# A change to a kernel

A Trainium2 kernel in raw Bass. Each change is traced through the code before it is run; then its result is given, and at the end why.

## The inputs

From the reference program:

~~~python
D_MODEL = 1024
BATCH = 1
SEQ = 256
DEPTH = 2
HEAD_DIM = 64
BLOCK = 128
SWA_Q_HEADS = 8
SWA_KV_HEADS = 2
SWA_GROUP = SWA_Q_HEADS // SWA_KV_HEADS
SWA_WINDOW = 128
SB_HEADS = 8
ROPE_THETA = 10000.0
SWA_WIDTH = SWA_Q_HEADS * HEAD_DIM
SWA_KV_WIDTH = SWA_KV_HEADS * HEAD_DIM
SB_WIDTH = SB_HEADS * HEAD_DIM
N_BRANCHES = 2
OFF_K_SWA = SWA_WIDTH
OFF_V_SWA = OFF_K_SWA + SWA_KV_WIDTH
OFF_Q_SB = OFF_V_SWA + SWA_KV_WIDTH
OFF_K_SB = OFF_Q_SB + SB_WIDTH
OFF_V_SB = OFF_K_SB + SB_WIDTH
OFF_GATE_SWA = OFF_V_SB + SB_WIDTH
OFF_GATE_SB = OFF_GATE_SWA + D_MODEL
IN_COLS = OFF_GATE_SB + D_MODEL
IN_SPLITS = (OFF_K_SWA, OFF_V_SWA, OFF_Q_SB, OFF_K_SB, OFF_V_SB, OFF_GATE_SWA, OFF_GATE_SB)
PEER_HEADS = 8
PEER_NKEYS = 128
PEER_EXPERTS = PEER_NKEYS * PEER_NKEYS
PEER_TOPK = 16
PEER_QDIM = 256
PEER_HALF = PEER_QDIM // 2
PEER_CHUNK = 128
N_MOD = 6
NORM_EPS = 1e-6
NEG_INF = -1e30
kernel_name = "hybrid_swa_stickbreak_peer_adaln"
_drawn_inputs = setup_inputs
def setup_inputs(seed: int = 0) -> dict:
    key = jax.random.key(seed)
    ks = jax.random.split(key, 20)
    f32 = jnp.float32
    d = D_MODEL
    x = jax.random.normal(ks[0], (BATCH, SEQ, d), f32)
    c = jax.random.normal(ks[1], (BATCH, d), f32)
    offsets = jax.random.randint(ks[2], (BATCH, 1), 0, 512, dtype=jnp.int32)
    positions = (offsets + jnp.arange(SEQ, dtype=jnp.int32)[None, :]).astype(jnp.int32)
    ada_w = jax.random.normal(ks[3], (DEPTH, d, N_MOD * d), f32) * d ** -0.5
    ada_b = jax.random.normal(ks[4], (DEPTH, N_MOD * d), f32) * 0.02
    norm1_g = 1.0 + 0.02 * jax.random.normal(ks[5], (DEPTH, d), f32)
    w_in = jax.random.normal(ks[6], (DEPTH, d, IN_COLS), f32) * d ** -0.5
    swa_sinks = jax.random.normal(ks[7], (DEPTH, SWA_Q_HEADS), f32) * 0.5
    w_branch_swa = jax.random.normal(ks[8], (DEPTH, SWA_WIDTH, d), f32) * SWA_WIDTH ** -0.5
    w_branch_sb = jax.random.normal(ks[9], (DEPTH, SB_WIDTH, d), f32) * SB_WIDTH ** -0.5
    w_out = jax.random.normal(ks[10], (DEPTH, d, d), f32) * d ** -0.5
    norm2_g = 1.0 + 0.02 * jax.random.normal(ks[11], (DEPTH, d), f32)
    peer_wq = jax.random.normal(ks[12], (DEPTH, d, PEER_HEADS * PEER_QDIM), f32) * d ** -0.5
    peer_subkeys = jax.random.normal(ks[13], (DEPTH, PEER_HEADS, 2, PEER_NKEYS, PEER_HALF), f32) * PEER_HALF ** -0.5
    peer_u = jax.random.normal(ks[14], (DEPTH, PEER_EXPERTS, d), f32) * d ** -0.5
    peer_v = jax.random.normal(ks[15], (DEPTH, PEER_EXPERTS, d), f32) * PEER_HEADS ** -0.5
    final_g = 1.0 + 0.02 * jax.random.normal(ks[16], (d,), f32)
    return {"x": x, "c": c, "positions": positions, "ada_w": ada_w, "ada_b": ada_b,
            "norm1_g": norm1_g, "w_in": w_in, "swa_sinks": swa_sinks,
            "w_branch_swa": w_branch_swa, "w_branch_sb": w_branch_sb, "w_out": w_out,
            "norm2_g": norm2_g, "peer_wq": peer_wq, "peer_subkeys": peer_subkeys,
            "peer_u": peer_u, "peer_v": peer_v, "final_g": final_g}
def setup_inputs(seed=0):
    import zlib
    import numpy as np
    out = dict(_drawn_inputs(seed))
    spreads = {}
    factors = {'swa_sinks': 5.8, 'final_g': 2.815}
    for name, (base, spread) in spreads.items():
        noise = np.random.default_rng([zlib.crc32(name.encode()), seed]).standard_normal(out[name].shape)
        drawn = base * np.exp(spread * noise) if base else spread * noise
        out[name] = __import__('jax').numpy.asarray(drawn.astype(out[name].dtype))
    for name, factor in factors.items():
        out[name] = (out[name] * factor).astype(out[name].dtype)
    return out
~~~

## The kernel

This version passes the check below. Parts that the changes do not touch are left out, as marked.

~~~python
from contextlib import ExitStack
import numpy as np
import concourse.bass as bass
from concourse import mybir
F32 = mybir.dt.float32
F32R = mybir.dt.float32r
BF16 = mybir.dt.bfloat16
I32 = mybir.dt.int32
U32 = mybir.dt.uint32
ACT = mybir.ActivationFunctionType
ALU = mybir.AluOpType
AX = mybir.AxisListType
P = 128
D = 1024
KD = D // P
T = 256
TT = T // P
HD = 64
CH = KD * P
RAW = 4
W = 4
AHEAD = 3
POOL_LOW = 2
N_QA, N_V, N_QB, N_G, N_BR, N_OUT, N_WQ = 5, 5, 8, 16, 8, 8, 16
SPLITS = N_QA + N_V + N_QB + N_G + N_BR + N_OUT
CHUNKS = SPLITS + N_WQ
LOWS = 3
N_ADA, N_ADA1 = 48, 16
N_ADA2 = N_ADA - N_ADA1
ADA_FIRST = (0, 1, 2, 3, 4, 7, 9)
ADA_HEADS = len(ADA_FIRST)
ADA_STEPS = tuple(range(24))
ADA_BR = (1, 3, 5)
ADA_OUT = ADA_HEADS + len(ADA_STEPS) + len(ADA_BR)
ADA_WQ = (0, 0)
# ... lines 36 to 44 stand in the diff
M_QA = 0
M_V = M_QA + N_QA
M_QB = M_V + N_V
M_G = M_QB + N_QB
M_BR = M_G + N_G
M_OUT = M_BR + N_BR
M_WQ = M_OUT + N_OUT
assert ADA_OUT + N_OUT + len(ADA_WQ) + 4 == N_ADA
assert N_QA == N_V and RAW == W and SPLITS % 2 == 0 and M_V % 2 == 1
E_QA = 0
E_V = E_QA + N_QA
E_QB = E_V + N_V
E_WQ = E_QB + N_QB + N_G
E_SK = E_WQ + N_WQ
EVACS = E_SK
assert EVACS % 2 == 0
HALF = 64
PAIRS = 8
SWA = 4
BLOCKS = ((0, P), (P, 384))
UNITS = 16
PICKS = 16
SLOTS = UNITS * PICKS
# ... lines 68 to 78 stand in the diff
ROW = 2 * D
EXPERTS = 128 * 128
SHORT = [(n, n + 2) for n in range(SLOTS - PICKS, SLOTS - 2, 2)] + [(SLOTS - 2, SLOTS - 1), (SLOTS - 1, SLOTS)]
GROUP_OF = [(n, n + GROUP) for n in range(0, SLOTS - PICKS, GROUP)] + SHORT
GROUPS = len(GROUP_OF)
EARLY = SLOTS // TT + 16
SIG_STEPS = (21, 22, 23)
C_ID, C_TRI, C_ROT = 0, 128, 256
C_SWB = 384
C_SBB = C_SWB + 384
C_ONE = C_SBB + 384
C_IOTA = C_ONE + P
C_MISC = C_IOTA + 128
NCONST = C_MISC + 4
B_QK = 0
B_VT = B_QK + 13 * T
B_GT = B_VT + TT * 640
B_Y = B_GT + 16 * T
B_MG = B_Y + KD * T
B_AT = B_MG + KD * T
RU = 8
B_SQ = B_GT
PARK_AT = (0, CH, ROW, ROW + CH, 6 * ROW, 6 * ROW + CH, 7 * ROW, 7 * ROW + CH, 6 * ROW - CH)
PARKED = len(PARK_AT)
M_PARK = M_WQ + 4
STREAMED = CHUNKS - PARKED
B_ADA0 = B_SQ + 8 * T
B_H = B_Y
HB = HALF * T
B_QP = RING_BIG * ROW
QP = 4
B_SKV = B_QP + QP * T
B_Q = B_SKV + 16 * 256
B_SUB = 2 * HB - 16 * P
B_RMS = B_SUB - T
B_ADA = B_RMS - SA * CH
K_CUT, K_VAL, K_CAND, K_CCUT, K_REC, K_BEST8, K_POS = 0, 128, 160, 416, 672, 736, 752
assert K_CCUT == K_CAND + 256
K_BEST = 768
K_RECS = K_BEST + 256
K_PRES = K_RECS + 64
K_EXP = K_PRES + 32
K_SUM = K_EXP + 256
Q_DIAG = B_Q
Q_IDX = Q_DIAG + DIAGS * P
Q_DOT = Q_IDX + SLOTS
Q_ACT = Q_DOT + SLOTS
Q_NEG = Q_ACT + SLOTS
B_TK = Q_NEG + UNITS
B_CACT = max(B_AT + RU * 4 * 384, B_TK + K_SUM + 32)
B_SMALL = B_CACT + D
assert B_SMALL + 184 <= B_ADA
assert PARK_AT[3] + CH <= B_GT and PARK_AT[8] >= B_H + KD * T and 8 * ROW <= B_QP
assert 2 * ROW + ROW <= B_H and B_SQ + KD * T <= 4 * ROW <= B_H < 6 * ROW
assert B_MG + 14 * CH <= B_CACT and B_ADA0 + 2 * CH <= B_Y and B_CACT + D <= B_ADA and 2 * CH == ROW
B_YT0 = B_QP
# ... lines 135 to 144 left out
def constants():
# ... lines 146 to 149 left out
    for d in range(P):
        lo = d % HD < HD // 2
        c[d + HD // 2 if lo else d - HD // 2, C_ROT + d] = -1.0 if lo else 1.0
# ... lines 153 to 156 left out
    before = np.where(a[:, None] < a[None, :], 0.0, NEG)
# ... lines 158 to 167 left out
def build(nc, depth, consts, stream, ada, ada_pairs, subkeys, params, xT, cB, pos, final_g, pairs, outT):
    with ExitStack() as ctx:
# ... lines 170 to 203 left out
        acc_free = sem("acc_free")
# ... lines 205 to 242 left out
        row_in = [sem(f"row_in{r}") for r in range(RING)]
# ... lines 244 to 296 left out
        def row(L, n):
            r = SLOT_OF[n]
# ... lines 299 to 320 left out
        def nth(L, per_layer, k, i=0, per=0):
            return L * per_layer + i * per + k
        def ada_columns(L):
            return N_ADA if L + 1 < depth else N_ADA2
        def split(L, m, part, lo, hi):
            return wsp[:, nth(L, SPLITS, m) % W, part, lo:hi]
        def rows_landed(eng, L, n):
            uses = USES[SLOT_OF[n]]
            eng.wait_ge(row_in[SLOT_OF[n]], nth(L, len(uses) * 16, (uses.index(n) + 1) * 16))
# ... lines 330 to 345 left out
        def act_high(act, L, m, i=0):
# ... lines 347 to 350 left out
        def dve_low(dve, L, m, i=0):
# ... lines 352 to 356 left out
        def chunk_split(pe, L, m, i=0):
            pe.wait_ge(split_done, nth(L, SPLITS, m + 1, i, 4))
        def chunk_used(eng, L, m, i=0):
            eng.wait_ge(chunk_done, nth(L, SPLITS, W + m + 1, i, 4))
        TERMS = ((0, 1), (1, 0), (0, 0))
        def product(pe, out, m, k0=0, k1=KD, L=None, source=None, last=False):
            mm = None
            for k in range(k0, k1):
                if source is not None:
                    pe.wait_ge(src_done, nth(L, LOWS * KD, source * KD + k + 1))
                for n, (a, b) in enumerate(TERMS):
# ... lines 368 to 374 left out
        def _(sp):
# ... lines 376 to 381 left out
            def load_next(L, m):
# ... lines 383 to 387 left out
                else:
                    sp.wait_ge(wq_done, nth(L, N_WQ, before - M_WQ + 1))
# ... lines 390 to 411 left out
            for L in range(depth):
# ... lines 413 to 422 left out
                if L + 1 < depth:
# ... lines 424 to 427 left out
                    rows_landed(sp, L, SLOTS - 1)
# ... lines 429 to 438 left out
        def _(pe):
# ... lines 440 to 447 left out
            def ssq_half(L, t):
                for k in range(KD):
                    if t == 0 and k == 0:
                        pe.wait_ge(sq0_done, L + 1)
                    elif t == 1 and k % 4 == 0:
                        pe.wait_ge(sq1_done, 2 * L + k // 4 + 1)
                    mm = pe.matmul(yac[:, 1, t * P:(t + 1) * P], ones, col(B_SQT + k * P, P),
                                   start=(k == 0), stop=(k == KD - 1))
                mm.then_inc(ssq_done if t == 1 else ssq0_done, 1)
            def turn(L, t, source):
                for k in range(KD):
                    if t == 0 and k == 0:
                        pe.wait_ge(y0tok_taken, L + 1)
                    elif t == 1 and k % 4 == 0:
                        pe.wait_ge(ytok_taken[k // 4], L + 1)
                    mm = pe.transpose(pg[:, k // 4, k % 4 * P:(k % 4 + 1) * P], col(source + k * P, P), ident)
                    if t == 1 and k % 4 == 3:
                        mm.then_inc(yT_done, 1)
                if t == 0:
                    mm.then_inc(y0T_done, 1)
            def by_features(L, m, e, i=0, source=None):
                pe.wait_ge(acc_free, nth(L, EVACS, e + 1, i, 4))
# ... lines 470 to 472 left out
            def first_two(L, m, e, source):
                outs = [acc[:, (e + c) % 2, 0:T] for c in range(2)]
                for c in range(2):
                    pe.wait_ge(acc_free, nth(L, EVACS, e + c + 1))
                    chunk_split(pe, L, m + c)
                    for k in range(KD):
                        if c == 0:
                            pe.wait_ge(src_hi, nth(L, 4 * KD, source * KD + k + 1))
                        for n, a in enumerate((1, 0)):
# ... lines 482 to 490 left out
            def rotate(L, n):
                c = n if n < 4 else 12
                pe.wait_ge(acc_free, nth(L, EVACS, E_QA + n + 3))
# ... lines 494 to 496 left out
            def v_by_tokens(L, j):
# ... lines 498 to 500 left out
                for t in range(TT):
                    pe.wait_ge(acc_free, nth(L, EVACS, e + t + 1))
                    for k in range(KD):
                        for n, (a, b) in enumerate(TERMS):
# ... lines 505 to 511 left out
            def v_transposed(L):
                pe.wait_ge(acc_free, nth(L, EVACS, E_V + 3))
# ... lines 514 to 516 left out
            def pair_scores(L, p):
# ... lines 518 to 521 left out
                if p >= SWA:
                    pe.wait_ge(acc_free, nth(L, EVACS, E_QB + (p - SWA) * 2 + 1 + 3))
                for lo, hi in ((0, P), (P, 384)) if p < SWA else ((0, T), (T, 384)):
                    for a in range(2):
                        b = HD * a
                        if p < SWA:
                            q, k = qk(p), qk(12)
                            rows, cols = q[b:b + HD, 0:P] if lo == 0 else q[b:b + HD, P:T], k[b:b + HD, 0:hi - lo]
                        else:
                            q, k = qk(p), qk(4 + p)
                            rows, cols = (k[b:b + HD, 0:P], q[b:b + HD, 0:T]) if lo == 0 else (k[b:b + HD, P:T], q[b:b + HD, P:T])
                        mm = pe.matmul(pg[:, a, lo:hi], rows, cols, start=True, stop=True)
                mm.then_inc(sc_done, 1)
            def pair_middle(L, p):
# ... lines 536 to 538 left out
                elif p <= SWA:
# ... lines 540 to 553 left out
            def pair_values(L, p):
# ... lines 555 to 557 left out
                if p == SWA:
                    pe.wait_ge(acc_free, nth(L, EVACS, E_V + N_V + 2))
# ... lines 560 to 572 left out
            def query_chunk(L, c):
                e = E_WQ + c
                pe.wait_ge(acc_free, nth(L, EVACS, e + 1))
                raw_landed(pe, L, M_WQ + c)
                query(L, c, acc[:, e % 2, 0:T], 0, T).then_inc(wq_done, 1)
            def query_first(L):
                pe.wait_ge(acc_free, nth(L, EVACS, E_WQ + 2))
# ... lines 580 to 595 left out
            def h2_by_tokens(t):
                out = pg if t == 0 else acc
                for k in range(KD):
                    mm = pe.transpose(out[:, k // 4, k % 4 * P:(k % 4 + 1) * P], col(B_H + k * T + t * P, P), ident)
                mm.then_inc(h2tok_done, 1)
            def head_subkeys(L, h):
                pe.wait_ge(acc_free, nth(L, EVACS, E_WQ + 2 * h + 1 + 3))
                if h >= 2:
                    pe.wait_ge(sk_taken, nth(L, 8, h - 1))
                out = yac[:, 2 + h % 2, :]
                for t in range(0 if h else 1, TT):
                    for p in range(2):
                        mm = pe.matmul(out[:, (2 * t + p) * P:(2 * t + p + 1) * P],
                                       col(B_QP + (2 * h + p) % QP * T + t * P, P),
                                       col(B_SUB + (2 * h + p) * P, P), start=True, stop=True)
                mm.then_inc(sk_done, 1)
            def add_pick(L, n):
                t = n // (SLOTS // TT)
                pe.wait_ge(diag_done, nth(L, SLOTS, n + 1))
                for w in range(2):
                    mm = pe.matmul(yac[:, 2 * t + w, :], diag(n), row(L, n)[:, D + w * 512:D + (w + 1) * 512],
                                   start=(n % (SLOTS // TT) == 0), stop=(n % (SLOTS // TT) == SLOTS // TT - 1))
                    if n == SLOTS - 1 and w == 0:
                        mm.then_inc(half_done, 1)
                mm.then_inc(slot_done, 1)
            pe.wait_ge(con_in, 32)
            for L in range(depth):
                if L == 0:
                    ssq(1)
                first_two(L, M_QA, E_QA, 0)
                for c in range(2, N_QA):
                    by_features(L, M_QA + c, E_QA + c)
                by_features(L, M_V, E_V)
                rotate(L, 0)
                rotate(L, 1)
                for j in range(2):
                    v_by_tokens(L, j)
                    rotate(L, 2 + 2 * j)
                    if j == 0:
                        rotate(L, 3)
                        v_transposed(L)
                for s in range(N_QB + N_G):
                    by_features(L, M_QB + s, E_QB + s)
                    if s % 2 == 0 and s // 2 < PAIRS:
                        pair_scores(L, s // 2)
                    if s % 2 == 1 and 0 <= (s - 3) // 2 < PAIRS:
                        pair_middle(L, (s - 3) // 2)
                    if s % 2 == 0 and 0 <= (s - 6) // 2 < PAIRS:
                        pair_values(L, (s - 6) // 2)
                for i in range(N_BR // 4):
                    for c in range(4):
                        chunk_split(pe, L, M_BR + c, i)
                        pe.wait_ge(pg_free, nth(L, N_BR + N_OUT, c + 1, i, 4))
                        first = None if c or i else 1
                        last = 4 * i + c == N_BR - 1
                        product(pe, pg[:, c % 2, 0:T], nth(0, 0, M_BR + c, i, 4), 0, 4, L, first, last)
                        product(pe, pg[:, c % 2, T:2 * T], nth(0, 0, M_BR + c, i, 4), 4, 8, L, first,
                                last).then_inc(chunk_done, 1)
                for i in range(N_OUT // 4):
                    for c in range(4):
                        chunk_split(pe, L, M_OUT + c, i)
                        pe.wait_ge(pg_free, nth(L, N_BR + N_OUT, N_BR + c + 1, i, 4))
                        product(pe, pg[:, c % 2, 0:T], M_OUT + c, L=L,
                                source=None if c else 2).then_inc(chunk_done, 1)
                        k = 4 * i + c - 2
                        if k >= 0:
# ... lines 662 to 690 stand in the diff
        def _(act):
            a = Steps(act, act_step)
            act.sem_inc(acc_free, 2)
            nc_act = nc.scalar
            def squares(k0, k1):
                for k in range(k0, k1):
                    nc_act.activation(col(B_SQ + k * T, T), x[:, k * T:(k + 1) * T], ACT.Square).then_inc(sq_done, 1)
            def inverse_root(t0, t1):
                a.link(nc_act.activation(rms[:, t0:t1], yac[:, 1, t0:t1], ACT.Ln, bias=eps, scale=1.0 / D))
                return nc_act.activation(rms[:, t0:t1], rms[:, t0:t1], ACT.Exp, scale=-0.5)
            def root(norm):
                if norm == 1:
                    act.preload_act_table_set("natural_log_exp_and_others")
                act.wait_ge(ssq_done, norm)
                inverse_root(0 if norm % 2 == 0 or norm == 1 else P, T).then_inc(rms_done, 1)
            def modulated(L, w):
                for k in range(KD):
                    act.wait_ge(xn_done, nth(L, 2 * KD, w * KD + k + 1))
                    out = col(B_H + k * T, T) if w else hs[:, 0, k * T:(k + 1) * T]
                    nc_act.activation(out, col(B_H + k * T, T), ACT.Identity,
                                      bias=mod[:, 24 * w + k:24 * w + k + 1]).then_inc(src_hi, 1)
            def out_square(L, c):
                act.wait_ge(pg_free, nth(L, N_BR + N_OUT, 2 + N_BR + c + 1))
                squares(c, c + 1)
            def store(L, m, e, dst, i=0):
                chunk_used(act, L, m, i)
                nc_act.activation(dst, acc[:, e % 2, 0:T], ACT.Copy).then_inc(acc_free, 1)
            def query_store(L, c):
                act.wait_ge(wq_done, nth(L, N_WQ, c + 1))
                nc_act.activation(col(B_QP + c % QP * T, T), acc[:, (E_WQ + c) % 2, 0:T],
                                  ACT.Copy).then_inc(acc_free, 1)
            def query_first_store(L):
                pair_of = col(B_QP, 2 * T).rearrange("p (c t) -> p c t", t=T)
                act.wait_ge(q0_done, L + 1)
                nc_act.activation(pair_of[:, :, 0:P], acc[:, 0:2, 0:P], ACT.Copy).then_inc(q0_taken, 1)
                act.wait_ge(sk0_done, L + 1)
                nc_act.activation(col(B_SKV, 256), yac[:, 2, 0:256], ACT.Copy).then_inc(sk0_taken, 1)
                act.wait_ge(wq_done, nth(L, N_WQ, 2))
                nc_act.activation(pair_of[:, :, P:T], acc[:, 0:2, P:T], ACT.Copy).then_inc(acc_free, 2)
            def v_store(L, j, t):
                if t == 0:
                    act.wait_ge(v0_done, nth(L, 2, j + 1))
                else:
                    chunk_used(act, L, M_V + 2 + 2 * j)
                nc_act.activation(vtok(t)[:, P + 2 * P * j:P + 2 * P * (j + 1)],
                                  acc[:, (E_V + 1 + 2 * j + t) % 2, 0:2 * P], ACT.Copy).then_inc(acc_free, 1)
            def gate_sigmoid(L, c):
                act.wait_ge(acc_free, nth(L, EVACS, E_QB + N_QB + N_BR + c + 1 + 2))
                both = col(B_GT, 16 * T).rearrange("p (b c t) -> p b (c t)", b=2, t=T)[:, :, c * T:(c + 1) * T]
                nc_act.activation(both, both, ACT.Sigmoid).then_inc(sig_done, 1)
            def pair_a1(L, p):
                act.wait_ge(d1_done, nth(L, PAIRS, p + 1))
                s = st[:, p % 4, :]
                if p < SWA:
                    for b, (lo, hi) in enumerate(BLOCKS):
                        for w in range(2):
                            n = 2 * b + w
                            nc_act.activation(pair(p, 1)[:, w, lo:hi], pair(p, 0)[:, w, lo:hi], ACT.Exp,
# ... lines 749 to 764 left out
            def store_subkeys(L, h):
                act.wait_ge(sk_done, nth(L, 8, h + 1))
                if h == 0:
                    nc_act.activation(col(B_SKV + 8 * 256, 256), yac[:, 2, 256:512], ACT.Copy).then_inc(sk_taken, 1)
                    return
                both = col(B_SKV, 16 * 256).rearrange("p (t c) -> p t c", t=TT)[:, :, h * 256:(h + 1) * 256]
                nc_act.activation(both, yac[:, 2 + h % 2, :].rearrange("p (t c) -> p t c", t=TT),
                                  ACT.Copy).then_inc(sk_taken, 1)
# ... lines 773 to 777 left out
            def pick_gelu(L, g):
                act.wait_ge(dot_done, nth(L, GROUPS, g + 1))
                n, end = GROUP_OF[g]
                nc_act.activation(col(Q_ACT + n, end - n), col(Q_DOT + n, end - n),
                                  ACT.Gelu).then_inc(gelu_done, 1)
            def pick_diag(L, g):
                act.wait_ge(weight_done, nth(L, GROUPS, g + 1))
                for n in range(*GROUP_OF[g]):
                    if n >= DIAGS:
                        act.wait_ge(slot_done, nth(L, SLOTS, n - DIAGS + 1))
                    nc_act.activation(diag(n), ident, ACT.Copy, scale=col(Q_ACT + n)).then_inc(diag_done, 1)
# ... lines 789 to 793 left out
            for L in range(depth):
# ... lines 795 to 813 left out
                    v_store(L, j, 0)
                    v_store(L, j, 1)
                    act_high(act, L, M_V + 2 + 2 * j + AHEAD)
                    if j == 0:
                        act_high(act, L, M_V + 3 + AHEAD)
                act.preload_act_table_set("natural_log_exp_and_others")
                for s in range(N_QB + N_G + 1):
                    if s < N_QB + N_G:
                        act_high(act, L, M_QB + s + AHEAD)
                    else:
                        for k in range(KD):
                            if k < KD - 1:
                                act.wait_ge(hs_read, nth(L, 2 * (KD - 1), k + 1))
                            else:
                                chunk_used(act, L, M_G + N_G - 1)
                            act.wait_ge(y_taken, nth(L, PAIRS, k + 1))
                            nc_act.activation(hs[:, 0, k * T:(k + 1) * T], col(B_Y + k * T, T),
                                              ACT.Copy).then_inc(src_hi, 1)
                    if 1 <= s:
                        c = s - 1
                        dst = qk((8 if c % 2 else 4) + c // 2) if c < N_QB else col(B_GT + (c - N_QB) * T, T)
                        store(L, M_QB + c, E_QB + c, dst)
                    if s % 2 == 0 and 0 <= (s - 2) // 2 < PAIRS:
                        pair_a1(L, (s - 2) // 2)
                    if s % 2 == 0 and 0 <= (s - 4) // 2 < PAIRS:
                        pair_a2(L, (s - 4) // 2)
                    for c, step in enumerate(SIG_STEPS):
                        if step == s:
                            if c == 0:
                                act.preload_act_table(ACT.Sigmoid)
                            gate_sigmoid(L, c)
                a.clear()
                for i in range(N_BR // 4):
                    for c in range(4):
                        if 4 * i + c >= len(SIG_STEPS):
                            gate_sigmoid(L, 4 * i + c)
                        act_high(act, L, M_BR + c + AHEAD, i)
                for k in range(KD):
                    if k < KD - 1:
                        act.wait_ge(hs_read, nth(L, 2 * (KD - 1), KD - 1 + k + 1))
                    else:
                        chunk_used(act, L, M_BR + N_BR - 1)
                    act.wait_ge(pg_free, nth(L, N_BR + N_OUT, 2 + k + 1))
                    nc_act.activation(hs[:, 0, k * T:(k + 1) * T], col(B_MG + k * T, T),
                                      ACT.Copy).then_inc(src_hi, 1)
                act.preload_act_table_set("natural_log_exp_and_others")
                for c in range(N_OUT):
                    if M_OUT + c + AHEAD < SPLITS:
                        act_high(act, L, M_OUT + c + AHEAD)
                    if c:
                        out_square(L, c - 1)
                out_square(L, N_OUT - 1)
                root(nth(L, 2, 2))
# ... lines 867 to 891 stand in the diff
                    if g == EARLY // GROUP + 4:
                        act.wait_ge(x0_taken, L + 1)
                        nc_act.activation(col(B_SQT, KD * P).rearrange("p (k t) -> p k t", t=P),
                                          token_half(x[:, :], 0), ACT.Square).then_inc(sq0_done, 1)
                    if L + 1 < depth and GROUP_OF[g][1] == SLOTS - 6:
                        act.wait_ge(slot_done, nth(L, SLOTS, max(USES[RING_BIG][-1], USES[RING_BIG + 1][-1]) + 1))
                        act_high(act, L + 1, 0)
                        act_high(act, L + 1, 1)
                    if g == EARLY // GROUP + 8:
                        act.preload_act_table_set("natural_log_exp_and_others")
                        act.wait_ge(ssq0_done, L + 1)
                        inverse_root(0, P).then_inc(rms0_done, 1)
                    if g % 4 == 0 and g // 4 + 1 < UNITS:
                        pick_exp(L, g // 4 + 1)
                act.preload_act_table_set("natural_log_exp_and_others")
                act.wait_ge(half_done, L + 1)
                nc_act.activation(col(B_YT1, D // 2), yac[:, 2, :], ACT.Copy).then_inc(ytok_taken[0], 1)
                for w in range(2):
                    act.wait_ge(x1_taken, 2 * L + w + 1)
                    nc_act.activation(col(B_SQT + w * 4 * P, 4 * P).rearrange("p (k t) -> p k t", t=P),
                                      token_half(x[:, :], 1, 4 * w, 4 * w + 4), ACT.Square).then_inc(sq1_done, 1)
                a.clear()
            root(2 * depth + 1)
        @block.vector
        def _(dve):
            v = nc.vector
            d = Steps(dve, dve_step)
            dve.sem_inc(pg_free, 2)
            def final_half(t, dst, signal):
                for k in range(KD):
                    ins = v.scalar_tensor_tensor(col(dst + k * P, P), x[:, k * T + t * P:k * T + (t + 1) * P],
                                                 fg[:, k:k + 1], rms[:, t * P:(t + 1) * P], ALU.mult, ALU.mult)
                    if t == 1 or k == KD - 1:
                        ins.then_inc(signal, 1)
            def normalised(norm, gain, low=None):
                if norm == 1:
                    dve.wait_ge(mod_ready, 1)
                dve.wait_ge(rms_done, norm)
                for k in range(KD):
                    v.scalar_tensor_tensor(col(B_H + k * T, T), x[:, k * T:(k + 1) * T], gain[:, k:k + 1], rms,
                                           ALU.mult, ALU.mult).then_inc(xn_done, 1)
                if low:
                    for k in range(KD):
                        low(k)
            def source(L, s, w):
                def low(k):
                    dve.wait_ge(src_hi, nth(L, 4 * KD, s * KD + k + 1))
                    v.scalar_tensor_tensor(hs[:, 1, k * T:(k + 1) * T], col(B_H + k * T, T),
                                           mod[:, 24 * w + k:24 * w + k + 1],
                                           hs[:, 0, k * T:(k + 1) * T].bitcast(F32),
                                           ALU.add, ALU.subtract).then_inc(src_done, 1)
                normalised(nth(L, 2, w + 1), gs[:, w * KD:(w + 1) * KD], low)
            def source_low(L, s, src):
# ... lines 945 to 964 left out
            def pair_d1(L, p):
                dve.wait_ge(sc_done, nth(L, PAIRS, p + 1))
                z, s = pg[:, :, 0:384], st[:, p % 4, :]
                if p < SWA:
                    d.link(v.scalar_tensor_tensor(pair(p, 0), z, HD ** -0.5, both(con[:, C_SWB:C_SWB + 384]),
                                                  ALU.mult, ALU.add))
                    for b, (lo, hi) in enumerate(BLOCKS):
                        d.mark(v.tensor_reduce(s[:, 2 * b:2 * b + 2], pair(p, 0)[:, :, lo:hi], AX.X, ALU.max))
# ... lines 973 to 980 left out
            def pair_d2(L, p):
                dve.wait_ge(a1_done, nth(L, PAIRS, p + 1))
                s = st[:, p % 4, :]
                if p < SWA:
                    d.link(v.tensor_tensor(s[:, 16:20], s[:, 8:12], s[:, 12:16], ALU.add))
                    d.link(v.reciprocal(s[:, 20:24], s[:, 16:20]))
                    for b, (lo, hi) in enumerate(BLOCKS):
                        w = pair(p, 1)[:, :, lo:hi]
                        ins = v.tensor_tensor(w, w, s[:, 20 + 2 * b:22 + 2 * b].unsqueeze(2).to_broadcast(
                            [P, 2, hi - lo]), ALU.mult)
# ... lines 991 to 1000 left out
            def top8(values, best, index):
                d.link(v.max(best, values))
                return v.max_index(index, best, values)
            def top16(values, cut, best, index):
                d.mark(top8(values, best[:, 0:8], index[:, 0:8]))
                d.link(v.match_replace(cut, best[:, 0:8], values, LOWEST))
                d.link(top8(cut, best[:, 8:16], index[:, 8:16]))
            def scores_in(L, h):
                if h == 0:
                    dve.wait_ge(sk0_taken, L + 1)
                else:
                    dve.wait_ge(sk_taken, nth(L, 8, h + 1))
# ... lines 1013 to 1066 left out
            def topk_part(L, i, part):
                if part < 2:
                    subkey_topk(i, part)
                elif i == 0:
                    first_eight(L) if part == 2 else second_eight(L)
                elif part == 2:
                    pair_topk(i)
                else:
                    topk_record(L, i)
# ... lines 1076 to 1084 left out
            def pick_dots(L, g):
                for n in range(*GROUP_OF[g]):
                    t = n // (SLOTS // TT)
                    if n % (SLOTS // TT) == 0:
                        dve.wait_ge(h2tok_done, nth(L, TT, t + 1))
                    rows_landed(dve, L, n)
                    h2 = (pg if t == 0 else acc)[:, :, :].rearrange("p w c -> p (w c)")
                    ins = v.tensor_tensor_reduce(row(L, n)[:, 0:D], row(L, n)[:, 0:D], h2, 1.0, 0.0, ALU.mult, ALU.add,
                                                 col(Q_DOT + n))
                ins.then_inc(dot_done, 1)
            def unit_gates(L, u):
                dve.wait_ge(gexp_done, nth(L, UNITS, u + 1))
                d.link(v.reciprocal(top(K_SUM + 16 + u, 1), top(K_SUM + u, 1)))
                d.link(v.tensor_scalar(top(K_EXP + 16 * u, 16), top(K_EXP + 16 * u, 16), top(K_SUM + 16 + u, 1), None,
                                       ALU.mult))
            def pick_weights(L, g):
                dve.wait_ge(gelu_done, nth(L, GROUPS, g + 1))
                n, end = GROUP_OF[g]
                a = col(Q_ACT + n, end - n)
                v.tensor_tensor(a, a, top(K_EXP + n, end - n), ALU.mult).then_inc(weight_done, 1)
# ... lines 1105 to 1111 left out
            for part in (TWO_PI_1, TWO_PI_2, TWO_PI_3):
                d.link(v.scalar_tensor_tensor(ang, turns, -part, ang, ALU.mult, ALU.add))
# ... lines 1114 to 1128 left out
            for L in range(depth):
# ... lines 1130 to 1135 left out
                for m in range(M_QB):
                    dve_low(dve, L, m + AHEAD)
                    if M_V <= m:
                        rope(L, m - M_V)
                    if m in ADA_FIRST:
                        ada_next(L, ADA_FIRST.index(m))
                dve.wait_ge(vT_done, nth(L, 1, 1))
                v.tensor_copy(col(B_VT, TT * 640).rearrange("p (t f) -> p t f", t=TT)[:, :, 0:P],
                              yac[:, 1, 0:T].rearrange("p (t f) -> p t f", t=TT)).then_inc(vtok_ready, 1)
                v.tensor_scalar(nsinks[:, :].rearrange("p (q a) -> p q a", a=2),
                                sinks.rearrange("p (a q) -> p q a", a=2), -1.0, None, ALU.mult)
                for s in range(N_QB + N_G):
                    if s % 2 == 1 and s // 2 < PAIRS:
                        pair_d1(L, s // 2)
                    if s % 2 == 0 and SWA <= (s - 4) // 2 < PAIRS:
                        pair_d3(L, (s - 4) // 2)
                    if s % 2 == 1 and 0 <= (s - 7) // 2 < PAIRS:
                        pair_out(L, (s - 7) // 2)
                    dve_low(dve, L, M_QB + s + AHEAD)
                    if s in ADA_STEPS:
                        ada_next(L, ADA_HEADS + ADA_STEPS.index(s))
                    if s % 2 == 0 and 0 <= (s - 2) // 2 < PAIRS:
                        pair_d2(L, (s - 2) // 2)
                source_low(L, 1, B_Y)
                dve.wait_ge(acc_free, nth(L, EVACS, E_WQ + 2))
                dve.wait_ge(ada_free, nth(L, N_ADA, 24))
                d.link(v.tensor_tensor(mod[:, N_ADA1:40], mod[:, N_ADA1:40], par[:, N_ADA1:40], ALU.add))
                d.link(v.scalar_tensor_tensor(gs[:, KD:2 * KD], mod[:, 32:40], 1.0, par[:, 56:64],
                                              ALU.add, ALU.mult))
                d.clear()
                for i in range(N_BR // 4):
                    for c in range(4):
                        dve_low(dve, L, M_BR + c + AHEAD, i)
                        if 4 * i + c in ADA_BR:
                            ada_next(L, ADA_HEADS + len(ADA_STEPS) + ADA_BR.index(4 * i + c))
                        chunk_used(dve, L, M_BR + c, i)
                        dve.wait_ge(sig_done, nth(L, N_BR, c + 1, i, 4))
                        ga = big[:, bass.ds(nth(i, 4 * T, B_GT + c * T), T)]
                        gb = big[:, bass.ds(nth(i, 4 * T, B_GT + (8 + c) * T), T)]
                        d.mark(v.tensor_tensor(ga, ga, pg[:, c % 2, 0:T], ALU.mult))
                        d.link(v.tensor_tensor(gb, gb, pg[:, c % 2, T:2 * T], ALU.mult))
                        v.tensor_tensor(big[:, bass.ds(nth(i, 4 * T, B_MG + c * T), T)], ga, gb,
                                        ALU.add).then_inc(pg_free, 1)
                    d.clear()
                source_low(L, 2, B_MG)
                for c in range(N_OUT):
                    if M_OUT + c + AHEAD < SPLITS:
                        dve_low(dve, L, M_OUT + c + AHEAD)
                    ada_next(L, ADA_OUT + c)
                    chunk_used(dve, L, M_OUT + c)
                    xc = x[:, c * T:(c + 1) * T]
                    v.scalar_tensor_tensor(xc, pg[:, c % 2, 0:T], mod[:, 16 + c:17 + c],
                                           xc, ALU.mult, ALU.add).then_inc(pg_free, 1)
                normalised(nth(L, 2, 2), gs[:, KD:2 * KD])
                for n in range(len(ADA_WQ)):
# ... lines 1191 to 1221 stand in the diff
                            for k in range(KD):
                                ins = add_half(0, k)
                            ins.then_inc(x0_taken, 1)
                        if g == EARLY // GROUP + 10:
                            dve.wait_ge(rms0_done, L + 1)
                            if L + 1 == depth:
                                dve.wait_ge(gain_in, 16)
                                final_half(0, B_OUT0, out0_done)
                        if L + 1 < depth:
                            if u == ADA_UNIT:
                                ada_next(L, N_ADA - 4 + q)
                            if GROUP_OF[g] == SHORT[0]:
                                dve.wait_ge(ada_free, nth(L, N_ADA, N_ADA))
                                next_mods(L + 1)
                            if g == GROUPS - 1:
                                dve_low(dve, L + 1, 0)
                                dve_low(dve, L + 1, 1)
                    d.clear()
                dve.wait_ge(slot_done, nth(L, SLOTS, SLOTS))
                v.tensor_copy(col(B_YT1 + D // 2, D // 2), yac[:, 3, :]).then_inc(ytok_taken[1], 1)
                for w in range(2):
                    dve.wait_ge(yT_done, nth(L, 2, w + 1))
                    for k in range(4 * w, 4 * w + 4):
                        ins = add_half(1, k)
                    ins.then_inc(x1_taken, 1)
                d.clear()
            dve.wait_ge(rms_done, 2 * depth + 1)
            final_half(1, B_H, xn_done)
        @block.gpsimd
        def _(pool):
            g = nc.gpsimd
            for L in range(depth):
                def load_ada(a):
                    n = L * N_ADA + a
                    if n >= SA:
                        pool.wait_ge(ada_free, n - SA + AP)
                    pool.dma_start(adab(a % SA, AP * CH), ada_pairs[n // AP, :, :]).then_inc(
                        ada_in[a // AP % AB], 16)
                if L == 0:
                    pool.wait_ge(first_ada_in[KD - 1], 32)
                for a in range(0, ada_columns(L), AP):
                    load_ada(a)
                def gather(n):
                    r = SLOT_OF[n]
                    before = USES[r].index(n) - 1
                    if before >= 0:
                        pool.wait_ge(slot_done, L * SLOTS + USES[r][before] + 1)
                    elif r >= RING_BIG:
                        pool.wait_ge(chunk_done, (L + 1) * SPLITS + min(r - RING_BIG + 1, W))
                    elif r in (4, 5):
                        pool.wait_ge(h2tok_done, L * TT + TT)
                    else:
                        inside = [j for j, at in enumerate(PARK_AT) if at // ROW == r]
                        if inside:
                            pool.wait_ge(wq_done, nth(L, N_WQ, M_PARK - M_WQ + inside[-1] + 1))
                    g.indirect_dma_start(row(L, n), None, pairs,
                                         bass.IndirectOffsetOnAxis(ap=col(Q_IDX + n).bitcast(U32), axis=0)).then_inc(
                        row_in[SLOT_OF[n]], 16)
                for n in range(SLOTS):
                    if n == 0:
                        pool.wait_ge(index_done, L * (UNITS + 1) + 1)
                    elif n == 8 or n % PICKS == 0:
# ... lines 1284 to 1344 left out
~~~

## The check

Each version is built for the chip and then run in the instruction-level simulator with its race detector on. The run must end, and the outputs must be finite and agree with the reference within bounds. A version can fail by a data race, a semaphore race, a deadlock, NaN or inf, wrong values, a read of memory that it has not written, or a refusal by the build. The simulator fills memory that was never written with NaN and refuses most reads of bytes that still belong to an earlier tile.

## Change 1, to the kernel above

~~~diff
--- before.py
+++ after.py
@@ -36,9 +36,11 @@
 ADA_UNIT = 13
 H2TOK_WQ = 3
 EXP_WQ = 4
-GELU_WQ = (6, 8, 10, 12)
-PICKS_WQ = (7, 9, 11, 13)
-LOOK = 3
+AHEAD_WQ = 8
+WQ_BEHIND = {0: 8, 1: 9, 3: 10, 4: 11, 6: 12, 7: 13, 9: 14, 10: 15}
+HEAD_BEHIND = {0: 3, 2: 4, 5: 5, 8: 6}
+LAST_WQ = 10
+LOOK = 2
 SA = 4
 AP = 2
 AB = SA // AP
@@ -68,11 +70,13 @@
 RING = 14
 LATE = 6
 RING_BIG = RING - LATE
-FIRST = [8, 9, 10, 11, 12, 13, 2, 3, 0, 1, 6, 7]
-CYCLE = FIRST[:2] + [4, 5] + FIRST[2:]
-BRIDGE = CYCLE[:12] + FIRST[:2] + CYCLE[12:]
-LAST_CYCLE = BRIDGE[2:]
-SLOT_OF = (FIRST * 2 + CYCLE * 8 + BRIDGE + LAST_CYCLE * 8)[:SLOTS]
+OPENING = [8, 9, 10, 11, 12, 13, 2, 3, 0, 1, 8, 9, 10, 11, 12, 13, 2, 3, 6,
+           0, 1, 8, 9, 10, 11, 12, 13, 2, 3, 6, 0, 7]
+TWELVE = [1, 8, 9, 10, 11, 12, 13, 2, 3, 6, 0, 7]
+CYCLE = [4, 5] + TWELVE
+SLOT_OF = (OPENING + TWELVE * 2 + [r for n, r in sorted(
+    (RING * t + CYCLE.index(r) - (2 * min(t, 4) if r == 8 else 0), r)
+    for r in range(RING) for t in range(SLOTS // RING))])[:SLOTS]
 USES = [[n for n in range(SLOTS) if SLOT_OF[n] == r] for r in range(RING)]
 DIAGS = 8
 GROUP = 4
@@ -662,29 +666,31 @@
                             ssq(nth(L, 2, 2), k, k + 1)
                 ssq(nth(L, 2, 2), N_OUT - 2, KD)
                 query_first(L)
-                for c in range(2, N_WQ):
+                for c in range(2, AHEAD_WQ):
                     query_chunk(L, c)
                     if c == 2:
                         head_subkeys(L, 0)
                     elif c == 3:
                         head_subkeys(L, 1)
-                    elif c >= 6 and c % 2 == 0:
-                        head_subkeys(L, c // 2 - 1)
+                    elif c == 6:
+                        head_subkeys(L, 2)
                     if c == H2TOK_WQ:
                         h2_by_tokens(0)
-                    for g, step in enumerate(PICKS_WQ):
-                        if step == c:
-                            for n in range(*GROUP_OF[g]):
-                                add_pick(L, n)
-                head_subkeys(L, 7)
-                pe.wait_ge(acc_free, nth(L, EVACS, EVACS + 2))
-                h2_by_tokens(1)
-                for n in range(GROUP_OF[len(PICKS_WQ)][0], SLOTS):
-                    add_pick(L, n)
-                    if n == EARLY:
-                        turn(L, 0, B_YT0)
-                    if n == EARLY + 24:
-                        ssq_half(L, 0)
+                for g, (lo, hi) in enumerate(GROUP_OF):
+                    for n in range(lo, hi):
+                        add_pick(L, n)
+                        if n == EARLY:
+                            turn(L, 0, B_YT0)
+                        if n == EARLY + 24:
+                            ssq_half(L, 0)
+                    if g in HEAD_BEHIND:
+                        head_subkeys(L, HEAD_BEHIND[g])
+                    if g in WQ_BEHIND:
+                        query_chunk(L, WQ_BEHIND[g])
+                    if g == LAST_WQ:
+                        head_subkeys(L, 7)
+                        pe.wait_ge(acc_free, nth(L, EVACS, EVACS + 2))
+                        h2_by_tokens(1)
                 turn(L, 1, B_YT1)
                 ssq_half(L, 1)
         @block.scalar
@@ -867,25 +873,28 @@
                 modulated(L, 1)
                 a.clear()
                 query_first_store(L)
-                for c in range(2, N_WQ):
+                for c in range(2, AHEAD_WQ - 1):
                     query_store(L, c)
                     if c == 2:
                         store_subkeys(L, 0)
                     elif c == 3:
                         store_subkeys(L, 1)
-                    elif c >= 6 and c % 2 == 0:
-                        store_subkeys(L, c // 2 - 1)
+                    elif c == 6:
+                        store_subkeys(L, 2)
                     if c == EXP_WQ:
                         pick_exp(L, 0)
-                    for g, step in enumerate(GELU_WQ):
-                        if step == c:
-                            pick_gelu(L, g)
-                            pick_diag(L, g)
-                store_subkeys(L, 7)
                 for g in range(GROUPS):
-                    if g >= len(GELU_WQ):
-                        pick_gelu(L, g)
-                        pick_diag(L, g)
+                    pick_gelu(L, g)
+                    pick_diag(L, g)
+                    if g == 0:
+                        query_store(L, AHEAD_WQ - 1)
+                    elif g - 1 in WQ_BEHIND and g - 1 != LAST_WQ:
+                        query_store(L, WQ_BEHIND[g - 1])
+                    if g - 1 in HEAD_BEHIND:
+                        store_subkeys(L, HEAD_BEHIND[g - 1])
+                    if g == LAST_WQ:
+                        query_store(L, N_WQ - 1)
+                        store_subkeys(L, 7)
                     if g == EARLY // GROUP - 2:
                         act.wait_ge(slot_done, nth(L, SLOTS, SLOTS // TT))
                         nc_act.activation(col(B_YT0, D), yac[:, 0:2, :], ACT.Copy).then_inc(y0tok_taken, 1)
@@ -1191,31 +1200,24 @@
                     ada_next(L, ADA_OUT + N_OUT + n)
                 for u in range(2):
                     scores_in(L, u)
-                    for part in range(4):
+                    for part in range(4 if u == 0 else 3):
                         topk_part(L, u, part)
-                unit_gates(L, 0)
-                for g in range(len(GELU_WQ)):
-                    pick_dots(L, g)
-                    pick_weights(L, g)
-                    if g < 2:
-                        if g == 0:
-                            scores_in(L, 2)
-                        topk_part(L, 2, 2 * g)
-                        topk_part(L, 2, 2 * g + 1)
                 dve.wait_ge(ada_free, nth(L, N_ADA, N_ADA2))
                 d.link(v.tensor_tensor(mod[:, 40:48], mod[:, 40:48], par[:, 40:48], ALU.add))
                 d.clear()
                 for u in range(UNITS):
-                    if u:
-                        unit_gates(L, u)
+                    unit_gates(L, u)
                     for q, g in enumerate(g for g in range(GROUPS) if GROUP_OF[g][0] // PICKS == u):
-                        if g >= len(GELU_WQ):
-                            pick_dots(L, g)
+                        pick_dots(L, g)
+                        if u == 0:
+                            pick_weights(L, g)
+                        if g == 0:
+                            topk_part(L, 1, 3)
                         if u + LOOK < UNITS:
                             if q == 0 and u + LOOK < 8:
                                 scores_in(L, u + LOOK)
                             topk_part(L, u + LOOK, q)
-                        if g >= len(GELU_WQ):
+                        if u:
                             pick_weights(L, g)
                         if g == EARLY // GROUP + 2:
                             dve.wait_ge(y0T_done, L + 1)
~~~

### Trace

1. The hunks.
- Constants: `GELU_WQ` and `PICKS_WQ` go. `AHEAD_WQ`, `WQ_BEHIND`, `HEAD_BEHIND` and `LAST_WQ` come, and `LOOK` goes from 3 to 2.
- `SLOT_OF`: a new order of row slots, hence new `USES`, `row_in` counts and gather waits.
- PE: query chunks 8 to 15 and heads 3 to 7 stand behind pick groups. This touches `acc` banks, `yac` banks 2 and 3, `wq_done`, `acc_free` and `sk_done`.
- ACT: stores of chunks 7 to 15 and subkeys 3 to 7 move into the group loop.
- DVE: record of unit 1 moves behind group 0's weights, unit 2 starts in unit 0's loop, and the `mod[:, 40:48]` sum comes before the picks.

2. Slot table. `OPENING` holds 19 + 13 = 32 entries and `TWELVE * 2` 24, so the sorted tail starts at n=56 and gives 200 of its 252. Slots 0..3 and 8..13 open at n=0..9; slot 8 recurs at 10, 21, 33, 45, 59. Slot 6 first appears at 18, 7 at 31, 4 and 5 at 56 and 57. In the tail slot 8 has keys 3, 15, 27, 39, 51, 65, ...; ties put the smaller slot first. The gap between uses of a slot never drops below ten, so no group of four needs a row freed by itself.

3. End of the table. For t>=4, slot 8 stands at 52+14t: 234, then 248. Slot 9 stands at 60+14t, last at 242. The last eight are 8, 3, 6, 0, 7, 4, 5, 1 at n=248..255. ACT waits, at `GROUP_OF[g][1] == SLOTS - 6`, for `slot_done` 249. Does it wait on a diagonal it has not issued? Group (248, 250) has its `pick_diag` earlier in the same trip, so pick 248 can finish. Gathers 249..255 need earlier uses at 235..241, all released. So `rows_landed(sp, L, SLOTS - 1)`, now on slot 1 with previous use 241, can also be met. No cycle.

4. First uses on the Pool queue. Slot 0 at n=8 asks `wq_done` 6 and slot 1 at n=9 asks 8; chunks up to 7 precede the groups. Slot 6 at n=18 asks 10, that is chunk 9, issued behind group 1; n=18 is in group 4. Slot 7 at n=31 asks 12, chunk 11, behind group 4; n=31 is in group 7. Slots 4 and 5 at n=56 ask `h2tok_done` 2, given behind group 10; n=56 is in group 14. Each wait comes from PE work placed before the group that consumes the row, and the parked bytes are read before they are overwritten.

5. `acc` pipeline. `query_chunk(c)` waits for the store of chunk c-2. ACT stores 2..6, then 7 in g=0, 8 in g=1, 9 in g=2, 10 in g=4, 11 in g=5, 12 in g=7, 13 in g=8, 14 and 15 in g=10. The increments of `acc_free` stay in chunk order. PE: chunk 8 behind group 0 needs store 6; chunk 9 behind group 1 needs store 7; chunk 12 behind group 6 needs 10; chunk 15 behind group 10 needs 13, from ACT g=8. All are available without ACT having to pass a later group.

6. Heads. `head_subkeys(h)` asks for store 2h+1. Head 3 behind group 0 needs chunk 7, stored in ACT g=0 after `pick_diag(L, g)`. Head 4 behind group 2 needs 9 (g=2); head 5 behind 5 needs 11 (g=5); head 6 behind 8 needs 13 (g=8); head 7 needs 15 (g=10). `sk_taken` h-1 needs `store_subkeys(h-2)`: head 5 needs subkeys 3, from g=1; head 6 needs 4, from g=3; head 7 needs 5, from g=6. All closed.

7. The `B_QP` ring of four. `query_store(c)` waits only for `wq_done` c+1, so head c//2-2 must precede chunk c on PE. Chunk 8 follows head 2 (at c=6), chunk 10 (group 3) follows head 3 (group 0), chunk 12 (group 6) head 4 (group 2), chunk 14 (group 9) head 5 (group 5). The TensorE page of the Trainium skill states that MATMULs start and complete in program order, so `wq_done` covers the earlier head's reads.

8. Diagonals: can ACT block on PE while PE blocks on ACT? `pick_diag(g)` needs picks through group g-2. ACT g=3 needs group 1, behind head 3 and chunk 8: stores 7 and 6, done. ACT g=8 needs group 6, behind head 5: store 11 in g=5. ACT g=11 needs group 9, behind head 6: store 13 in g=8. ACT g=13 needs group 11, behind chunk 15, head 7 and `acc_free` EVACS+2, all supplied by ACT g=10. No loop.

9. DVE. `scores_in(2)` in g=0 follows `pick_weights(0)` and waits for subkeys 2, stored by ACT at c=6. Scores 3 at g=4 come from ACT g=1, 4 at g=8 from g=3, 5 at g=12 from g=6, 6 at g=16 from g=9, 7 at g=20 from g=10. All earlier. Unit 1's part 3 runs before unit 2's part 0, so shared candidate scratch is not overwritten early. Units 0..13 have four groups, so units 2..15 get all four parts.

10. Indices and exponentials. Gather 16 waits for unit 1's record, issued after weights 0; it is consumed at group 4. Unit 2's record in g=3 serves n=32. `pick_exp(1)` at the end of ACT g=0 can depend on record 1, which needs only weights 0, already released by `pick_gelu(0)`. `unit_gates(1)` then has its `gexp_done`. The body of the record is left out. `K_PRES` is small, but the shorter `LOOK` brings fewer units in flight.

11. PSUM. Picks below 128 write `yac` banks 0 and 1 while heads use 2 and 3: disjoint banks. Picks from 128 on use 2 and 3 after group 10's subkeys 7, ordered by ACT's diagonals. `h2_by_tokens(1)` overwrites `acc` only after every store; `pg` keeps tokens 0 until `turn` behind n=144, as the earlier dots and `y0tok_taken` require. `mod[:, 40:48]` waits `N_ADA2`, and its steps lie before it.

12. Tail aliasing. `half_done` fires after w=0 of pick 255, while w=1 still reads the row. That row is now slot 1 of `big`. ACT then writes `B_YT1`, whose definition is left out, as is the full body of `row`. Whether `B_YT1` touches slot 1 cannot be settled from the printed lines; nothing printed puts it there. Rows 10 to 13 end earlier, at 243..246.

13. Weighing. No fault was found in waits, slot order or bank use. The riskiest new access is the `B_QP` store of chunks 8 to 15 beside the delayed heads; it closes by PE order and `act.wait_ge(wq_done, nth(L, N_WQ, c + 1))`. What remains is the unseen `B_YT1` placement against slot 1. The forecast is that the version passes.

Verdict before the run: it passes the check (chance of passing: 77 in 100).

### Result

The version passed the check. It also gave the right result on a Trainium2 chip.

## Why change 1 passed

A near version deadlocked:

~~~text
DeadlockException: Deadlock detected!
simulate(): machine quiescent with 52 timeline(s) still parked — deadlock:
  core 0 I-10035: parked on SemWait { wait: SyncWait { sync_type: semaphore, id: 190, ant_name: Some("gelu_done"), wait_mode: sem_ge_imm, wait_value: Some(66), wait_reg: None }, receive_overhead_ns: 7 }
  core 0 I-13154: parked on SemWait { wait: SyncWait { sync_type: semaphore, id: 123, ant_name: Some("ada_free"), wait_mode: sem_ge_imm, wait_value: Some(50), wait_reg: None }, receive_overhead_ns: 8 }
[cut]
~~~

From that version to this one:

~~~diff
--- before.py
+++ after.py
@@ -74,5 +74,8 @@
            0, 1, 8, 9, 10, 11, 12, 13, 2, 3, 6, 0, 7]
 TWELVE = [1, 8, 9, 10, 11, 12, 13, 2, 3, 6, 0, 7]
-SLOT_OF = (OPENING + TWELVE * 2 + ([4, 5] + TWELVE) * (SLOTS // RING))[:SLOTS]
+CYCLE = [4, 5] + TWELVE
+SLOT_OF = (OPENING + TWELVE * 2 + [r for n, r in sorted(
+    (RING * t + CYCLE.index(r) - (2 * min(t, 4) if r == 8 else 0), r)
+    for r in range(RING) for t in range(SLOTS // RING))])[:SLOTS]
 USES = [[n for n in range(SLOTS) if SLOT_OF[n] == r] for r in range(RING)]
 DIAGS = 8
~~~

The place that could most easily have broken is the ACT wait at `GROUP_OF[g][1] == SLOTS - 6`, that is g=64, picks 248 and 249. It asks `slot_done` for `max(USES[RING_BIG][-1], USES[RING_BIG + 1][-1]) + 1`, while ACT itself has yet to issue the gelus and diagonals of every later group.

The near version's tail repeats `[4, 5] + TWELVE` from n=56, so slot 8 stands at 59+14t, last at 255. ACT then waits for `slot_done` 256. Pick 255 needs a diagonal that ACT issues only later. The message fits: DVE's `pick_weights` is parked on `gelu_done` 66, the gelu of g=65, the first one behind that wait. The `ada_free` 50 wait is likely downstream.

The sorted list with `2 * min(t, 4) if r == 8` moves slot 8 earlier, to 52+14t from t=4 on. Its last use is 248; slot 9's is 242. The wait becomes 249, and `pick_diag` for (248, 250) stands before it in the same trip. The rule, from the code: an engine must not wait for a count that depends on its own later instructions. In the kernel before the change the last uses were 246 and 247, which made the wait 248.

The trace in hindsight. Step 3 decided it: it placed slot 8 last at 248, read the wait as 249 and saw that group (248, 250) has its diagonals already issued. This is exactly where the near version stopped, with 256. Recounted, the slot positions, `wq_done` values, store order and `B_QP` reuse hold; Step 12's doubt, whether `B_YT1` touches slot 1, rested on left-out lines; the passing run shows no fault from it on that input. Step 10 rested partly on the left-out record body and on a guess about `K_PRES`; the same run met no error there.

To carry over. When a change reorders which buffer slot each item uses, recompute the last use of any slot that a later wait names through `USES[...][-1]`, and check that the waiting engine has already issued everything needed to reach that count.
